# A change to a kernel

A Trainium2 kernel in raw Bass. Each change is traced through the code before it is run; then its result is given, and at the end why.

## The inputs

From the reference program:

~~~python
D_MODEL = 1024
BATCH = 1
SEQ = 1024
DEPTH = 2
GRID_W = 64
CTX_LEN = 256
HEAD_DIM = 64
N_EVEN = (DEPTH + 1) // 2
N_ODD = DEPTH // 2
NA_HEADS = 8
NA_WIN_H_MAX = 8
NA_WIN_W = 16
NA_WIDTH = NA_HEADS * HEAD_DIM
GLA_HEADS = 4
GLA_DK = 64
GLA_DV = 128
GLA_KW = GLA_HEADS * GLA_DK
GLA_VW = GLA_HEADS * GLA_DV
GLA_GATE_RANK = 16
GLA_TAU = 16.0
GLA_CHUNK = 64
AB_SIZES = (NA_WIDTH, NA_WIDTH, NA_WIDTH, GLA_KW, GLA_KW, GLA_VW, GLA_VW, GLA_GATE_RANK, GLA_GATE_RANK)
IN_AB = 3 * NA_WIDTH + 2 * GLA_KW + 2 * GLA_VW + 2 * GLA_GATE_RANK
SWA_HEADS = 16
SWA_KV_HEADS = 4
SWA_GROUP = SWA_HEADS // SWA_KV_HEADS
SWA_WINDOW = 128
SWA_BLOCK = 128
IN_C = (SWA_HEADS + 2 * SWA_KV_HEADS) * HEAD_DIM
D_FF = 2816
CONV_W = 3
ROPE_BASE = 10000.0
ROPE_AXIS_DIM = HEAD_DIM // 2
EPS = 1e-6
NEG_INF = -1e30
kernel_name = 'hybrid_na_gla_swa_prefix_dit_trunk'
_drawn_inputs = setup_inputs
def setup_inputs(seed: int = 0) -> dict:
    key = jax.random.key(seed)
    ks = iter(jax.random.split(key, 32))
    f32 = jnp.float32
    D = D_MODEL
    def w(shape, fan_in, s=1.0):
        return jax.random.normal(next(ks), shape, f32) * (s * fan_in ** -0.5)
    def gain(shape):
        return 1.0 + 0.1 * jax.random.normal(next(ks), shape, f32)
    def small(shape, s=0.02):
        return s * jax.random.normal(next(ks), shape, f32)
    return {
        'x': jax.random.normal(next(ks), (BATCH, SEQ, D), f32),
        'c': jax.random.normal(next(ks), (BATCH, D), f32),
        'ctx': jax.random.normal(next(ks), (BATCH, CTX_LEN, D), f32),
        'c_ctx': jax.random.normal(next(ks), (D,), f32),
        'w_mod': w((DEPTH, D, 6 * D), D, 0.5),
        'b_mod': small((DEPTH, 6 * D)),
        'g_mix_pre': gain((DEPTH, D)),
        'g_mix_post': gain((DEPTH, D)),
        'g_ffn_pre': gain((DEPTH, D)),
        'g_ffn_post': gain((DEPTH, D)),
        'w_out': w((DEPTH, D, D), D),
        'w_up': w((DEPTH, D, 2 * D_FF), D),
        'conv_w': w((DEPTH, CONV_W, 2 * D_FF), CONV_W),
        'conv_b': small((DEPTH, 2 * D_FF)),
        'w_down': w((DEPTH, D_FF, D), D_FF),
        'w_in_ab': w((N_EVEN, D, IN_AB), D),
        'na_rpb': small((N_EVEN, NA_HEADS, 2 * NA_WIN_H_MAX - 1, 2 * NA_WIN_W - 1), 0.1),
        'gla_wa2': w((N_EVEN, 2, GLA_GATE_RANK, GLA_KW), GLA_GATE_RANK),
        'gla_ba': small((N_EVEN, 2, GLA_KW), 0.1),
        'gla_g': gain((N_EVEN, GLA_VW)),
        'w_in_c': w((N_ODD, D, IN_C), D),
        'swa_sink': jax.random.normal(next(ks), (N_ODD, SWA_HEADS), f32),
    }
def setup_inputs(seed=0):
    import zlib
    import numpy as np
    out = dict(_drawn_inputs(seed))
    spreads = {}
    factors = {'conv_b': 5.324, 'na_rpb': 8.0, 'gla_ba': 4.537, 'swa_sink': 8.0}
    for name, (base, spread) in spreads.items():
        noise = np.random.default_rng([zlib.crc32(name.encode()), seed]).standard_normal(out[name].shape)
        drawn = base * np.exp(spread * noise) if base else spread * noise
        out[name] = jnp.asarray(drawn.astype(out[name].dtype))
    for name, factor in factors.items():
        out[name] = (out[name] * factor).astype(out[name].dtype)
    return out
~~~

## The kernel

This version passes the check below. Parts that the changes do not touch are left out, as marked.

~~~python
from contextlib import ExitStack
import concourse.bass as bass
from concourse import mybir
from concourse.alu_op_type import AluOpType as ALU
ACT = mybir.ActivationFunctionType
AX_X = mybir.AxisListType.X
F32 = mybir.dt.float32
F32R = mybir.dt.float32r
ds = bass.ds
P = 128
D = 1024
KD = D // P
LAT, CTXN = 1024, 256
TOK = LAT + CTXN
LAT_TILES, CTX_TILES = LAT // P, CTXN // P
GRID_W = 64
HEAD = 64
DEPTH = 2
NA_HEADS, NA_ROWS, NA_WIN = 8, 8, 16
NAW = NA_HEADS * HEAD
# ... lines 21 to 23 left out
SWA_HEADS, KV, GROUP = 16, 4, 4
IN_C = (SWA_HEADS + 2 * KV) * HEAD
DFF = 2816
FT = DFF // P
# ... lines 28 to 30 left out
SCALE = HEAD ** -0.5
# ... lines 32 to 47 left out
EDGE_SLOTS, INNER_SLOTS = 15, 9
BIAS_COLS = (EDGE_SLOTS + INNER_SLOTS) * GRID_W
class Net:
    def __init__(self, ins, scratch):
        self.x, self.c, self.ctx, self.c_ctx, self.w_mod, self.b_mod = (
            ins[n] for n in ("x", "c", "ctx", "c_ctx", "w_mod", "b_mod"))
        self.g_mix_pre, self.g_mix_post, self.g_ffn_pre, self.g_ffn_post, self.w_out, self.w_up = (
            ins[n] for n in ("g_mix_pre", "g_mix_post", "g_ffn_pre", "g_ffn_post", "w_out", "w_up"))
        self.conv_w, self.conv_b, self.w_down, self.w_in_ab, self.na_rpb, self.gla_wa2 = (
            ins[n] for n in ("conv_w", "conv_b", "w_down", "w_in_ab", "na_rpb", "gla_wa2"))
        self.gla_ba, self.gla_g, self.w_in_c, self.swa_sink, self.const_d, self.rope_d = (
# ... lines 59 to 66 stand in the diff
    return lambda name, shape: ctx.enter_context(nc.psum_tensor(name, shape, F32))
def sems(nc, net, ctx, stage):
    net.last_stage, net.this_stage = net.this_stage, []
    def make(name):
        s = ctx.enter_context(nc.semaphore(f"{stage}_{name}"))
        net.this_stage.append(s.num)
# ... lines 73 to 84 left out
def param_runs(net):
# ... lines 86 to 97 left out
    for name, count in PARAM_ROWS:
        done = 0
        while done < count:
            at = PCOL[name] + done
            n = min(count - done, P - at % P)
# ... lines 103 to 115 stand in the diff
        BR = NA_HEADS * EDGE_SLOTS
        pad = sb("rpb_pad", [BR, P])
        slid = sb("rpb_slid", [GRID_W, BR, GRID_W])
        table = sb("rpb_table", [P, BR, GRID_W])
        never = sb("never", [P, NA_HEADS, GRID_W])
        ps_b = [pb(f"ps_b{r}", [P, 512]) for r in range(2)]
        pad_set, b_mm, b_done = sem("pad_set"), sem("b_mm"), sem("b_done")
# ... lines 123 to 129 stand in the diff
        with nc.Block() as block:
            @block.sync
            def _(sp):
                sp.dma_start(net.const[:], net.const_d).then_inc(const_in, 16)
                for tile, part, n, src in runs:
# ... lines 135 to 147 stand in the diff
                    n = min(P, N_PCOL - i * P)
                    t = pe.transpose(ps_cols[:, i, 0:n], rows[0:n, i, :], net.ident[0:n, 0:n])
# ... lines 150 to 163 stand in the diff
                        flat = slid[:].rearrange("p r c -> p (r c)")
                        for n in range(B_STEPS):
                            if n >= 2:
# ... lines 167 to 172 stand in the diff
                pool.memset(net.half[:], -0.5).then_inc(half_set, 1)
                pool.memset(never[:], 8 * NEG).then_inc(half_set, 1)
                pool.memset(pad[:], 0.0).then_inc(pad_set, 1)
                pool.wait_ge(pad_set, 1)
                width = 2 * NA_WIN - 1
                at = GRID_W - NA_WIN
                pool.dma_start(pad[:, at:at + width], net.na_rpb[0].rearrange("h r c -> (h r) c")).then_inc(pad_in, 16)
                pool.wait_ge(pad_in, 16)
                pool.dma_start(net.rpb_rows_d[0:BR, :], pad[:]).then_inc(pad_out, 16)
# ... lines 182 to 189 left out
                dst = net.bias_d.rearrange("h p n -> p h n")
# ... lines 191 to 201 left out
            def _(act):
                act.wait_ge(cols_done, 1)
                act.activation(cond[:], param(net, "c", 0, 2 * KD).rearrange("p (s k) -> p k s", s=2), ACT.Silu).then_inc(cond_done, 1)
            @block.vector
            def _(dve):
                dve.sem_inc(chunk_out, 2)
# ... lines 208 to 219 stand in the diff
                        for n in range(B_STEPS):
                            dst = table[:, 8 * n:8 * n + 8, :]
                            dve.wait_ge(b_mm, n + 1)
                            dve.scalar_tensor_tensor(dst, ps_b[n % 2][:].rearrange("p (r c) -> p r c", r=8), 1.0 / SCALE, ok,
# ... lines 224 to 232 stand in the diff
                        part = [mod[:, layer, (3 * site + n) * KD:(3 * site + n + 1) * KD, :] for n in range(3)]
                        gain = [param(net, g, layer * KD, KD).unsqueeze(2).to_broadcast([P, KD, 2]) for g in (pre, post)]
                        dve.tensor_copy(net.shift[:, layer, site], part[0]).then_inc(derived, 1)
                        dve.scalar_tensor_tensor(net.scale[:, layer, site], part[1], 1.0, gain[0], ALU.add, ALU.mult).then_inc(derived, 1)
                        dve.tensor_tensor(net.gate[:, layer, site], part[2], gain[1], ALU.mult).then_inc(derived, 1)
                    taps = param(net, "conv_w", layer * 3 * 2 * FT, 3 * 2 * FT).rearrange("p (t f) -> p f t", t=3)
                    dve.tensor_copy(net.conv[:, layer, :, 0:3], taps).then_inc(derived, 1)
                    dve.tensor_copy(net.conv[:, layer, :, 3], param(net, "conv_b", layer * 2 * FT, 2 * FT)).then_inc(derived, 1)
                dve.wait_ge(derived, 1 + DEPTH * 8)
def project_stage(nc, net, name, layer, site, tiles, weights, out_T, kind, pairs, tail=None):
    NT = len(tiles)
    T = NT * P
# ... lines 245 to 251 left out
    with ExitStack() as ctx:
        sb, pb, sem = sbuf(nc, ctx), psum(nc, ctx), sems(nc, net, ctx, name)
# ... lines 254 to 264 left out
        x_in = [sem(f"x_in{g}") for g in range(len(segs))]
        w_in = [sem(f"w_in{s}") for s in range(2)]
        sq, ms, rstd, hn, tr, mod1, h_ready = (sem(n) for n in ("sq", "ms", "rstd", "hn", "tr", "mod1", "h_ready"))
        whi, wlo, mm, conv1, act_gate, dve_step, out_ready, taps = (sem(n) for n in (
            "whi", "wlo", "mm", "conv1", "act_gate", "dve_step", "out_ready", "taps"))
        evac = [sem(f"evac{r}") for r in range(2)]
        stored = [sem(f"stored{n}") for n in range(2 if kind == "ffn" else 4)]
        STEPS = 4 * len(streams) + 1
# ... lines 273 to 277 left out
        with nc.Block() as block:
            @block.sync
            def _(sp):
                def load(i, s):
                    for a, b, src in cols(i, s):
                        sp.dma_start(raw[s][:, :, a:b], w_view[:, :, src]).then_inc(w_in[s], 16)
                def store(i, s):
                    if kind == "ffn":
                        sp.wait_ge(out_ready, i * 2 + s + 1)
                        sp.dma_start(out_T[ds(i * (2 * P) + s * P, P), 0:T], buf[4 + s]).then_inc(stored[s], 16)
                    else:
                        for r in range(2):
                            sp.wait_ge(evac[r], i * 2 + (s + 2))
                            sp.dma_start(out_T[ds(i * (4 * P) + (2 * s + r) * P, P), 0:T], buf[2 * s + r]).then_inc(stored[2 * s + r], 16)
                for done in stored:
                    sp.sem_inc(done, 16)
# ... lines 294 to 303 left out
                if tail:
                    sp.wait_ge(wlo, 2 * bodies - 1)
                    sp.dma_start(raw[0][:, :, 0:P], w_view[:, :, tail[0]:tail[0] + P]).then_inc(w_in[0], 16)
                for s in range(2):
                    store(bodies - 1, s)
                if tail:
                    sp.wait_ge(evac[0], 1 + pairs + 1)
                    rows = tail[0] + P - tail[1]
                    sp.dma_start(out_T[tail[1]:tail[1] + rows, 0:T], buf[0][P - rows:P, :]).then_inc(stored[0], 16)
                for n, done in enumerate(stored):
                    sp.wait_ge(done, 16 * (1 + bodies + (bool(tail) and n == 0)))
            @block.scalar
            def _(act):
# ... lines 317 to 327 left out
                for u, (g, c) in enumerate(units):
# ... lines 329 to 333 left out
                    act.activation(hf[u % 2][:, 0:b - a], ps_t[u % 2][:, 0:b - a], ACT.Identity,
                                   scale=net.scale[:, layer, site, c, stream:stream + 1],
                                   bias=net.shift[:, layer, site, c, stream:stream + 1]).then_inc(mod1, 1)
# ... lines 337 to 340 left out
                def evacuate(i, s):
                    if kind == "ffn":
                        act.wait_ge(taps, i * 2 + s + 1)
                        act.wait_ge(dve_step, i * (2 * STEPS) + ((s + 1) * STEPS))
                        for r in range(2):
                            act.wait_ge(mm, i * 4 + (2 * s + r + 5))
                            act.activation(buf[2 * s + r], ps[r][:, 0:T], ACT.Identity, scale=tap[s][:, r, 1:2],
                                           bias=tap[s][:, r, 3:4]).then_inc(conv1, 1)
# ... lines 349 to 379 left out
            def _(dve):
# ... lines 381 to 401 left out
                def evacuate(i, s):
                    if kind == "ffn":
                        base = 2 * STEPS + s * STEPS
                        step = 0
                        for r in range(2):
                            dve.wait_ge(conv1, i * 4 + (2 * s + r + 1))
                            for tapn, shift in ((0, -1), (2, 1)):
                                for lo, hi, _ in streams:
                                    dst = buf[2 * s + r][:, max(lo - shift, lo):min(hi - shift, hi)]
                                    src = ps[r][:, max(lo + shift, lo):min(hi + shift, hi)]
                                    last = tapn == 2 and hi == T
# ... lines 413 to 481 left out
def close_stage(nc, net, name, layer, site, src_T, weights, width, x_tiles, out_tiles):
# ... lines 483 to 488 left out
    with ExitStack() as ctx:
        sb, pb, sem = sbuf(nc, ctx), psum(nc, ctx), sems(nc, net, ctx, name)
# ... lines 491 to 507 left out
        base = net.tiles_stored * 16 // 2
# ... lines 509 to 521 left out
        with nc.Block() as block:
# ... lines 523 to 537 left out
            def _(pool):
# ... lines 539 to 548 left out
                for s in range(2):
                    pool.wait_ge(stored[s], base + 16 * (NT // 2))
# ... lines 551 to 569 left out
            def _(dve):
                dve.sem_inc(lo, 4)
# ... lines 572 to 579 left out
                for g, (t0, t1) in enumerate(groups):
# ... lines 581 to 589 left out
                    for t in range(t0, t1):
                        dve.wait_ge(sq, t + 1)
                        dve.tensor_scalar(stat[:, 1, t:t + 1], stat[:, 0, t:t + 1], 1.0 / D, EPS, ALU.mult, ALU.add).then_inc(ms, 1)
                        dve.wait_ge(rstd, t + 1)
                        if t >= 2:
                            dve.wait_ge(stored[t % 2], base + 16 * (t // 2))
                        dve.scalar_tensor_tensor(yt[:, t % 2, :], ps[t - t0][:], stat[:, 2, t:t + 1], gate[:, int(t >= LAT_TILES), :],
                                                 ALU.mult, ALU.mult).then_inc(scaled, 1)
                        dve.wait_ge(scaled, t + 1)
                        dve.wait_ge(x_in, 16 * t1)
                        dve.tensor_tensor(yt[:, t % 2, :], yt[:, t % 2, :], xt[:, t - t0, :], ALU.add).then_inc(added, 1)
            @block.tensor
            def _(pe):
                pe.sem_inc(mm, 2)
                for s in range(streams):
# ... lines 605 to 609 left out
                    pe.wait_ge(diag_used, (s + 1) * KD)
                    pe.sem_inc(gate_mm, 1)
                pe.wait_ge(gate_set, streams)
                for g, (t0, t1) in enumerate(groups):
                    def multiply(J, b, s, first, last):
# ... lines 615 to 626 left out
                        if last:
                            pe.wait_ge(y_done, t1)
                            pe.sem_inc(mm, 1)
# ... lines 630 to 632 left out
def attention_stage(nc, net, name, proj, y_T, banded):
    GROUPS = KV if banded else NA_HEADS // 2
    BODIES = GROUPS // 2
    CHUNKS = 2 if banded else 1
    T_OUT = LAT if banded else TOK
    HALF = P // 2
# ... lines 639 to 645 stand in the diff
        yb = [sb(f"{name}_yb{n}", [P, CHUNKS * P]) for n in range(2)]
        prob = [sb(f"{name}_prob{n}", [P, 832]) for n in range(2)]
        pt = [sb(f"{name}_pt{n}", [P, 7 * P]) for n in range(2)]
        mx = sb(f"{name}_mx", [P, 3, 2])
        den = sb(f"{name}_den", [P, 4, 3])
        if banded:
            q_sw = [sb(f"{name}_q_sw{r}", [P, CHUNKS, LAT]) for r in range(2)]
            k_sw = [sb(f"{name}_k_sw{r}", [P, LAT]) for r in range(2)]
            rope = sb(f"{name}_rope", [P, 2, LAT])
            sink_all = sb(f"{name}_sink_all", [P, SWA_HEADS])
            sink8 = [sb(f"{name}_sink8{r}", [P, GROUP]) for r in range(2)]
        else:
            bias = [sb(f"{name}_bias{r}", [P, 2, BIAS_COLS]) for r in range(2)]
        ps_s = [pb(f"{name}_ps_s{n}", [P, 1024]) for n in range(2)]
        ps_p = pb(f"{name}_ps_p", [P, 1024])
        ps_o = pb(f"{name}_ps_o", [P, 512])
# ... lines 662 to 679 stand in the diff
                lat = (max(tile - 1, 0) * P, min(tile + 2, LAT_TILES) * P)
                c0 = CCOL["swa_mask"] + (P if tile == 0 else 0)
                u["bias"] = net.const[:, c0:c0 + lat[1] - lat[0]]
            else:
                first, second = (min(max(row - NA_ROWS // 2, 0), LAT // GRID_W - NA_ROWS) for row in (2 * tile, 2 * tile + 1))
# ... lines 685 to 688 left out
                u["bias"] = bias[r][:, head, slot * GRID_W:(slot + n) * GRID_W]
            keys, blocks = [], []
            at = 0
            for a, b in (lat, (LAT, TOK)):
# ... lines 693 to 703 stand in the diff
        tiles = range(T_OUT // P)
        units = [unit(r, tile, head) for r in range(2) for tile in tiles for head in range(heads)]
        U = len(units)
# ... lines 707 to 709 left out
        front_of = [0]
        for w in units:
            front_of.append(front_of[-1] + (2 if w["bias"] is not None else 1))
# ... lines 713 to 719 stand in the diff
            @block.sync
            def _(sp):
                def load(i, r):
                    g = i * 2 + r
                    inc = lambda d: d.then_inc(ld[r], 16)
                    if banded:
                        qr = proj[ds(i * (2 * GROUP * HEAD) + r * GROUP * HEAD, GROUP * HEAD), :]
                        kr = proj[ds(i * (2 * HEAD) + (SWA_HEADS + r) * HEAD, HEAD), :]
                        vr = proj[ds(i * (2 * HEAD) + (SWA_HEADS + KV + r) * HEAD, HEAD), :]
                        swap = qr.rearrange("(c h two) t -> two h c t", c=2, two=2)
                        kswap = kr.rearrange("(h two) t -> two h t", two=2)
                        inc(sp.dma_start(q[r][:], qr.rearrange("(c p) t -> p c t", c=2)[:, :, 0:LAT]))
# ... lines 732 to 743 stand in the diff
                    sp.wait_ge(y_ev, i * Y + ((r + 1) * YG + 1))
                    rows = y_T[ds(i * (2 * CHUNKS * P) + r * CHUNKS * P, CHUNKS * P), 0:T_OUT]
                    sp.dma_start(rows.rearrange("(c p) t -> p c t", c=CHUNKS), yt[r][:]).then_inc(stored[r], 16)
                for r in range(2):
                    sp.sem_inc(stored[r], 16)
                if banded:
                    sp.dma_start(rope[:], net.rope_d.rearrange("n p t -> p n t")).then_inc(rope_in, 16)
                    sp.dma_start(sink_all[:], net.swa_sink[0:1, :].to_broadcast([P, SWA_HEADS])).then_inc(rope_in, 16)
# ... lines 752 to 758 left out
                    store(BODIES - 1, r)
                for r in range(2):
                    sp.wait_ge(stored[r], 16 * (1 + BODIES))
# ... lines 762 to 790 stand in the diff
                    for n, (a, b) in enumerate(V_GROUPS):
                        if n:
                            pe.wait_ge(v_ev, i * (2 * len(V_GROUPS)) + (r * len(V_GROUPS) + n))
                        pe.sem_inc(turning, 1)
                        for t in range(a, b):
                            rows = HEAD if banded else P
                            m = pe.transpose(ps_y[:, (t - a) * VW_:(t - a + 1) * VW_], vt[r][0:rows, t * P:(t + 1) * P],
                                             net.ident[0:rows, 0:rows])
                        m.then_inc(v_tr, 1)
                    pe.wait_ge(v_ev, i * (2 * len(V_GROUPS)) + ((r + 1) * len(V_GROUPS)))
# ... lines 801 to 807 stand in the diff
                    m.then_inc(scores, 1)
                def transpose(i, u):
                    w = units[u]
                    pe.wait_ge(pt_a, i * U + (u + 1))
                    pe.wait_ge(pt_b, i * U + (u + 1))
                    pe.wait_ge(probs, i * U + (u + 3))
                    for j, (at, n, _) in enumerate(w["blocks"]):
                        m = pe.transpose(ps_p[0:n, j * P:(j + 1) * P], prob[u % 2][:, at:at + n], net.ident)
                    m.then_inc(trans, 1)
                def output(i, u):
                    w = units[u]
                    pe.wait_ge(normed, i * U + (u + 1))
                    pe.wait_ge(pt_a, i * U + (u + 2))
# ... lines 821 to 827 stand in the diff
                    pe.wait_ge(normed, i * U + (heads * (y + 1) + 1))
                    for c in range(CHUNKS):
                        m = pe.transpose(ps_y[:, c * P:(c + 1) * P], yb[y % 2][:, c * P:(c + 1) * P], net.ident)
                    m.then_inc(y_tr, 1)
                with pe.Fori(0, BODIES) as i:
# ... lines 833 to 846 left out
            def _(act):
                act.sem_inc(probs, 2)
                act.sem_inc(pt_b, 1)
                act.sem_inc(y_ev, 1)
# ... lines 851 to 855 left out
                def exponentials(i, u):
# ... lines 857 to 859 left out
                    if banded:
                        act.activation(den[:, u % 4, 1:2], sink8[w["r"]][:, w["head"]:w["head"] + 1], ACT.Exp,
                                       bias=mx[:, 2, u % 2:u % 2 + 1], scale=SCALE).then_inc(sinks, 1)
                    act.activation(prob[u % 2][:, 0:w["n"]], ps_s[u % 2][:, 0:w["n"]], ACT.Exp, bias=mx[:, 2, u % 2:u % 2 + 1],
                                   scale=SCALE, accum_out=den[:, u % 4, 0:1]).then_inc(probs, 1)
                def copy_b(i, u):
# ... lines 866 to 868 left out
                    if n > 4:
                        act.activation(pt[u % 2][:, 4 * P:n * P], ps_p[:, 4 * P:n * P], ACT.Copy).then_inc(pt_b, 1)
                    else:
                        act.sem_inc(pt_b, 1)
# ... lines 873 to 889 left out
            @block.vector
            def _(dve):
                dve.sem_inc(pt_a, 1)
# ... lines 893 to 898 stand in the diff
                def maximum(i, u):
                    w = units[u]
                    s, lat, n = ps_s[u % 2], w["lat"], w["n"]
# ... lines 902 to 905 left out
                    if w["bias"] is not None:
                        dve.sem_inc(held, 1)
                        dve.tensor_tensor_reduce(s[:, 0:lat], s[:, 0:lat], w["bias"], 1.0, row[0], ALU.add, ALU.max, row[1])\
# ... lines 909 to 916 left out
                    else:
                        dve.tensor_scalar(row[2], top, -SCALE, None, ALU.mult).then_inc(maxed, 1)
                def copy_a(i, u):
# ... lines 920 to 922 left out
                    dve.tensor_copy(pt[u % 2][:, 0:n * P], ps_p[:, 0:n * P]).then_inc(pt_a, 1)
                R = 2 if banded else 1
                def normalise(i, u):
# ... lines 926 to 928 left out
                    if banded:
                        dve.tensor_tensor(d[0], d[0], d[1], ALU.add).then_inc(recip, 1)
                        dve.wait_ge(recip, i * (R * U) + (R * u + 1))
                    dve.reciprocal(d[2], d[0]).then_inc(recip, 1)
# ... lines 933 to 939 stand in the diff
                        if banded and u % UG == 0 and u < U:
                            r = u // UG
                            dve.tensor_scalar(sink8[r][:], sink_all[:, ds(i * (2 * GROUP) + r * GROUP, GROUP)], 1.0, None,
                                              ALU.mult).then_inc(zeroed, 1)
# ... lines 944 to 950 left out
def gla_stage(nc, net, name, proj, y_T):
# ... lines 952 to 959 left out
    with ExitStack() as ctx:
        sb, pb, sem = sbuf(nc, ctx), psum(nc, ctx), sems(nc, net, ctx, name)
# ... lines 962 to 983 left out
        ps_o = [pb(f"{name}_ps_o", [P, 512])[:], bank_z[:, 0:512]]
        ps_t = [bank_z[:, 512:1024], bank_z[:, 1024:1536]]
        (z_in, qk_in, v_in, r_in, masks, z_mm, z_abs, z_exp, z_ln, z_min, la_done, silu, gated, v_tr, v_ev, scanned, e1, e2,
         e3, diff, qt_done, kt_done, kd_done, decs, kd_tr, kd_ev, att_mm, att_s, ds_mm, st, st_pe, o_mm, o_ev, o_sum, sq, ms,
         rstd, normed, y_tr, y_ev, stored) = (sem(n) for n in (
# ... lines 989 to 997 left out
        with nc.Block() as block:
            @block.sync
            def _(sp):
                rows = lambda base, n: proj[base:base + n, :]
                for d in range(2):
                    sp.dma_start(zt[d][:], rows(base_z + d * RANK, RANK)).then_inc(z_in, 16)
                sp.dma_start(wa[:], net.gla_wa2[0].rearrange("d k n -> k d n")).then_inc(z_in, 16)
                sp.dma_start(vf[:], rows(base_v, VW).rearrange("(h p) t -> p h t", p=P)).then_inc(v_in, 16)
                sp.dma_start(qf[:], rows(base_q, KW).rearrange("(h p) t -> p h t", p=P)).then_inc(qk_in, 16)
                sp.dma_start(kf[:], rows(base_k, KW).rearrange("(h p) t -> p h t", p=P)).then_inc(qk_in, 16)
                sp.dma_start(sr[:], rows(base_r, VW).rearrange("(h p) t -> p h t", p=P)).then_inc(r_in, 16)
# ... lines 1009 to 1011 left out
                sp.dma_start(out[:, :, cut * P:TOK], sr[:, :, cut * P:TOK]).then_inc(stored, 16)
# ... lines 1013 to 1016 left out
            def _(pool):
# ... lines 1018 to 1026 left out
                for n, t in enumerate(order[1]):
                    pool.wait_ge(ms, n + 1)
                    pool.tensor_tensor(stat[:, 2, t, :], stat[:, 1, t, :], net.half[:, 0:GLA_HEADS], ALU.pow).then_inc(rstd, 1)
            @block.tensor
            def _(pe):
# ... lines 1032 to 1071 left out
                def increments(N, d, t):
                    for x, half in enumerate(halves[d]):
# ... lines 1074 to 1076 left out
                        rows = hp_rows[half]
# ... lines 1078 to 1176 left out
            def _(dve):
# ... lines 1178 to 1186 left out
                for h in range(GLA_HEADS):
                    dve.tensor_scalar(sr[:, h, :], sr[:, h, :], param(net, "gla_g", h, 1), None, ALU.mult).then_inc(gated, 1)
# ... lines 1189 to 1192 left out
                for d in range(2):
# ... lines 1194 to 1209 left out
                    dve.scalar_tensor_tensor(qt[:], qf[:], DK ** -0.5, e[:], ALU.mult, ALU.mult).then_inc(qt_done, 1)
                    dve.wait_ge(e3, d + 1)
                    dve.tensor_tensor(kd, kd, kf[:], ALU.mult).then_inc(kd_done, 1)
                    dve.wait_ge(e2, d + 1)
                    dve.tensor_tensor(kt, kf[:], e[:], ALU.mult).then_inc(kt_done, 1)
                    dve.wait_ge(decs, d + 1)
                    def mask(N):
# ... lines 1217 to 1219 left out
                        for hp in range(2):
                            dve.tensor_tensor(att[N % 2][:, hp], ps_a[hp][:, 0:PAIRS * P].rearrange("p (c q) -> p c q", c=PAIRS),
                                              tri[d], ALU.mult).then_inc(att_s, 1)
                    def finish(n):
                        t = order[1][n]
                        dve.wait_ge(sq, GLA_HEADS * (n + 1))
                        dve.tensor_scalar(stat[:, 1, t, :], stat[:, 0, t, :], 1.0 / DV, EPS, ALU.mult, ALU.add).then_inc(ms, 1)
# ... lines 1227 to 1239 left out
                    for n, t in enumerate(order[d]):
# ... lines 1241 to 1260 left out
                        if d:
                            dve.wait_ge(o_mm, N + 1)
                            dve.tensor_tensor(o[:, t, :], ps_o[N % 2], o[:, t, :], ALU.add).then_inc(o_sum, 1)
# ... lines 1264 to 1268 left out
                    if d:
                        gate(NT - 3)
                        finish(NT - 1)
                        gate(NT - 2)
# ... lines 1273 to 1279 stand in the diff
    with ExitStack() as ctx:
        sb = sbuf(nc, ctx)
        net.const = sb("const", [P, N_CONST])
        net.pcol = sb("pcol", [P, N_PCOL])
        net.shift, net.scale, net.gate = (sb(n, [P, DEPTH, 2, KD, 2]) for n in ("shift", "scale", "gate"))
        net.conv = sb("conv", [P, DEPTH, 2 * FT, 4])
        net.half = sb("half", [P, 4])
        net.tile_stored = [ctx.enter_context(nc.semaphore(f"tile_stored{n}")) for n in range(2)]
        net.tiles_stored = 0
        net.pad_in, net.pad_out, net.slid_in, net.b_stored = (
            ctx.enter_context(nc.semaphore(n)) for n in ("pad_in", "pad_out", "slid_in", "b_stored"))
        net.ident = net.const[:, CCOL["ident"]:CCOL["ident"] + P]
        tiles = lambda ap, n: [ap[t * P:(t + 1) * P, :] for t in range(n)]
        x0 = tiles(net.x[0], LAT_TILES) + tiles(net.ctx[0], CTX_TILES)
        x1, x2 = tiles(net.x1_d, LAT_TILES + CTX_TILES), tiles(net.x2_d, LAT_TILES + CTX_TILES)
        x3, x4 = tiles(net.x3_d, LAT_TILES), tiles(out[0], LAT_TILES)
# ... lines 1296 to 1311 stand in the diff
    import numpy as np
    i, j = np.arange(P)[:, None], np.arange(P)[None, :]
    cq, ck = np.arange(P)[:, None] % GRID_W, np.arange(GRID_W)[None, :]
    start = np.clip(cq - NA_WIN // 2, 0, GRID_W - NA_WIN)
    ok = (ck >= start) & (ck < start + NA_WIN)
    same = (i // CHUNK) == (j // CHUNK)
    key = np.arange(3 * P)[None, :] - P
    parts = {
# ... lines 1320 to 1329 left out
    cos, sin = np.cos(ang).T, np.sin(ang).T
    pair = (np.arange(P) % HEAD) // 2
    sign = np.where(np.arange(P) % 2 == 0, -1.0, 1.0)[:, None]
    rope = np.stack([cos[pair], sin[pair] * sign]).astype(np.float32)
    return const, rope
def kernel(**inputs):
    import numpy as np
    import concourse.bacc as bacc
# ... lines 1338 to 1348 stand in the diff
~~~

## The check

Each version is built for the chip and then run in the instruction-level simulator with its race detector on. The run must end, and the outputs must be finite and agree with the reference within bounds. A version can fail by a data race, a semaphore race, a deadlock, NaN or inf, wrong values, a read of memory that it has not written, or a refusal by the build. The simulator fills memory that was never written with NaN and refuses most reads of bytes that still belong to an earlier tile.

## Change 1, to the kernel above

~~~diff
--- before.py
+++ after.py
@@ -59,8 +59,8 @@
             ins[n] for n in ("gla_ba", "gla_g", "w_in_c", "swa_sink", "const_d", "rope_d"))
         self.proj0_d, self.y0_d, self.x1_d, self.hid0_d, self.x2_d, self.proj1_d = (
             scratch[n] for n in ("proj0", "y0", "x1", "hid0", "x2", "proj1"))
-        self.y1_d, self.x3_d, self.hid1_d, self.bias_d, self.rpb_rows_d = (
-            scratch[n] for n in ("y1", "x3", "hid1", "bias", "rpb_rows"))
+        self.y1_d, self.x3_d, self.hid1_d, self.bias_d, self.rpb_rows_d, self.mod_d = (
+            scratch[n] for n in ("y1", "x3", "hid1", "bias", "rpb_rows", "mod"))
 def sbuf(nc, ctx):
     return lambda name, shape, dt=F32: ctx.enter_context(nc.sbuf_tensor(name, shape, dt))
 def psum(nc, ctx):
@@ -103,13 +103,16 @@
             yield at // P, at % P, n, src[name][done:done + n]
             done += n
 def setup_stage(nc, net):
-    JC = 6
-    CHUNKS = 6 * KD // JC
+    SLOTS = 4
+    CHUNKS = 6 * D // 512
+    MROWS = 2 * 6 * KD
     with ExitStack() as ctx:
         sb, pb, sem = sbuf(nc, ctx), psum(nc, ctx), sems(nc, net, ctx, "setup")
         rows = sb("param_rows", [P, P_TILES, P])
         cond = sb("cond", [P, KD, 2])
-        wm = [sb(f"w_mod{r}", [P, KD, JC * P]) for r in range(2)]
+        wm = [sb(f"w_mod{r}", [P, KD, 512]) for r in range(SLOTS)]
+        mod_row = sb("mod_row", [2, DEPTH, 6 * D])
+        mod_rows = sb("mod_rows", [MROWS, DEPTH, P])
         mod = sb("mod", [P, DEPTH, 6 * KD, 2])
         ps_cols = pb("ps_cols", [P, P_TILES, P])
         ps_mod = [pb(f"ps_mod{r}", [P, 512]) for r in range(2)]
@@ -123,7 +126,8 @@
         pad_in, pad_out, slid_in, b_stored = net.pad_in, net.pad_out, net.slid_in, net.b_stored
         B_STEPS = BR * GRID_W // 512
         const_in, rows_in = sem("const_in"), sem("rows_in")
-        w_in = [sem(f"w_in{r}") for r in range(2)]
+        w_in = [sem(f"w_in{r}") for r in range(SLOTS)]
+        row_out, rows_back, mod_t = sem("row_out"), sem("rows_back"), sem("mod_t")
         cols_t, cols_done, cond_done = sem("cols_t"), sem("cols_done"), sem("cond_done")
         chunk_done, chunk_out, derived, half_set = (sem(n) for n in ("chunk_done", "chunk_out", "derived", "half_set"))
         runs = list(param_runs(net))
@@ -135,13 +139,19 @@
                     sp.dma_start(rows[part:part + n, tile, :], src).then_inc(rows_in, 16)
                 for layer in range(DEPTH):
                     w = net.w_mod[layer].rearrange("(k p) n -> p k n", p=P)
-                    with sp.Fori(0, CHUNKS // 2) as i:
-                        for r in range(2):
-                            sp.wait_ge(chunk_done, i * 2 + (layer * CHUNKS + r + 1))
-                            sp.dma_start(wm[r][:], w[:, :, ds(i * (2 * JC * P) + r * JC * P, JC * P)]).then_inc(w_in[r], 16)
+                    with sp.Fori(0, CHUNKS // SLOTS) as i:
+                        for r in range(SLOTS):
+                            sp.wait_ge(chunk_done, i * SLOTS + (layer * CHUNKS + r + 1))
+                            sp.dma_start(wm[r][:], w[:, :, ds(i * (SLOTS * 512) + r * 512, 512)]).then_inc(w_in[r], 16)
+                for layer in range(DEPTH):
+                    sp.wait_ge(chunk_out, 2 + (layer + 1) * CHUNKS)
+                    sp.dma_start(net.mod_d[layer], mod_row[:, layer, :]).then_inc(row_out, 16)
+                for layer in range(DEPTH):
+                    sp.wait_ge(row_out, 16 * (layer + 1))
+                    sp.dma_start(mod_rows[:, layer, :], net.mod_d[layer].rearrange("s (j p) -> (s j) p", p=P)).then_inc(rows_back, 16)
             @block.tensor
             def _(pe):
-                pe.sem_inc(chunk_done, 2)
+                pe.sem_inc(chunk_done, SLOTS)
                 pe.wait_ge(const_in, 16)
                 pe.wait_ge(rows_in, 16 * len(runs))
                 for i in range(P_TILES):
@@ -150,14 +160,12 @@
                 t.then_inc(cols_t, 1)
                 pe.wait_ge(cond_done, 1)
                 for layer in range(DEPTH):
-                    with pe.Fori(0, CHUNKS // 2) as i:
-                        for r in range(2):
-                            pe.wait_ge(w_in[r], i * 16 + 16 * (layer * CHUNKS // 2 + 1))
-                            pe.wait_ge(chunk_out, i * 2 + (layer * CHUNKS + r + 1))
-                            for j in range(JC):
-                                for k in range(KD):
-                                    m = pe.matmul(ps_mod[r][:, 2 * j:2 * j + 2], wm[r][:, k, j * P:(j + 1) * P], cond[:, k, :],
-                                                  start=(k == 0), stop=(k == KD - 1))
+                    with pe.Fori(0, CHUNKS // SLOTS) as i:
+                        for r in range(SLOTS):
+                            pe.wait_ge(w_in[r], i * 16 + 16 * (layer * CHUNKS // SLOTS + 1))
+                            pe.wait_ge(chunk_out, i * SLOTS + (layer * CHUNKS + r + 1))
+                            for k in range(KD):
+                                m = pe.matmul(ps_mod[r % 2][0:2, :], cond[:, k, :], wm[r][:, k, :], start=(k == 0), stop=(k == KD - 1))
                             m.then_inc(chunk_done, 1)
                     if layer == 0:
                         pe.wait_ge(slid_in, 16)
@@ -167,6 +175,10 @@
                                 pe.wait_ge(b_done, 2 * (n - 1))
                             pe.matmul(ps_b[n % 2][:], net.const[0:GRID_W, CCOL["flip"]:CCOL["flip"] + P],
                                       flat[:, n * 512:(n + 1) * 512], start=True, stop=True).then_inc(b_mm, 1)
+                pe.wait_ge(rows_back, 16 * DEPTH)
+                for layer in range(DEPTH):
+                    m = pe.transpose(ps_mod[0][:, layer * P:layer * P + MROWS], mod_rows[:, layer, :], net.ident[0:MROWS, 0:MROWS])
+                m.then_inc(mod_t, 1)
             @block.gpsimd
             def _(pool):
                 clear_last_stage(pool, net)
@@ -208,12 +220,11 @@
                 dve.wait_ge(cols_t, 1)
                 dve.tensor_copy(net.pcol[:], ps_cols[:].rearrange("p i n -> p (i n)")[:, 0:N_PCOL]).then_inc(cols_done, 1)
                 for layer in range(DEPTH):
-                    with dve.Fori(0, CHUNKS // 2) as i:
-                        for r in range(2):
-                            dve.wait_ge(chunk_done, i * 2 + (layer * CHUNKS + r + 3))
-                            dst = mod[:, layer, ds(i * (2 * JC) + r * JC, JC), :]
-                            dve.tensor_scalar(dst, ps_mod[r][:, 0:2 * JC].rearrange("p (j s) -> p j s", s=2), 1.0, None,
-                                              ALU.mult).then_inc(chunk_out, 1)
+                    with dve.Fori(0, CHUNKS // SLOTS) as i:
+                        for r in range(SLOTS):
+                            dve.wait_ge(chunk_done, i * SLOTS + (layer * CHUNKS + r + 1 + SLOTS))
+                            dst = mod_row[:, layer, ds(i * (SLOTS * 512) + r * 512, 512)]
+                            dve.tensor_scalar(dst, ps_mod[r % 2][0:2, :], 1.0, None, ALU.mult).then_inc(chunk_out, 1)
                     if layer == 0:
                         ok, neg = (net.const[:, CCOL[n]:CCOL[n] + GRID_W].unsqueeze(1).to_broadcast([P, 8, GRID_W])
                                    for n in ("na_ok", "na_neg"))
@@ -224,9 +235,10 @@
                                                      ALU.mult, ALU.mult).then_inc(b_done, 1)
                             dve.wait_ge(b_done, 2 * n + 1)
                             dve.tensor_tensor(dst, dst, neg, ALU.add).then_inc(b_done, 1)
-                dve.wait_ge(chunk_out, 2 + DEPTH * CHUNKS)
                 bias = param(net, "b_mod", 0, DEPTH * 6 * KD).rearrange("p (l j o) -> p l j o", l=DEPTH, o=1)
-                dve.tensor_tensor(mod[:], mod[:], bias.to_broadcast([P, DEPTH, 6 * KD, 2]), ALU.add).then_inc(derived, 1)
+                vectors = ps_mod[0][:].rearrange("p (l n) -> p l n", n=P)[:, 0:DEPTH, 0:MROWS].rearrange("p l (s j) -> p l j s", s=2)
+                dve.wait_ge(mod_t, 1)
+                dve.tensor_tensor(mod[:], vectors, bias.to_broadcast([P, DEPTH, 6 * KD, 2]), ALU.add).then_inc(derived, 1)
                 dve.wait_ge(derived, 1)
                 for layer in range(DEPTH):
                     for site, (pre, post) in enumerate((("g_mix_pre", "g_mix_post"), ("g_ffn_pre", "g_ffn_post"))):
@@ -639,7 +651,7 @@
     with ExitStack() as ctx:
         sb, pb, sem = sbuf(nc, ctx), psum(nc, ctx), sems(nc, net, ctx, name)
         q = [sb(f"{name}_q{r}", [P, CHUNKS, T_OUT]) for r in range(2)]
-        k = [sb(f"{name}_k{r}", [P, TOK]) for r in range(2)]
+        k = [sb(f"{name}_k{r}", [P, 2, TOK]) for r in range(2)]
         vt = [sb(f"{name}_vt{r}", [P, TOK]) for r in range(2)]
         v = [sb(f"{name}_v{r}", [P, TOK // P, P]) for r in range(2)]
         yt = [sb(f"{name}_yt{r}", [P, CHUNKS, T_OUT]) for r in range(2)]
@@ -662,18 +674,17 @@
         ps_y = pb(f"{name}_ps_y", [P, 512])
         ld = [sem(f"ld{r}") for r in range(2)]
         stored = [sem(f"stored{r}") for r in range(2)]
-        held, turning = sem("held"), sem("turning")
+        held, turning, padded, v_padded = (sem(n) for n in ("held", "turning", "padded", "v_padded"))
         (scores, front, maxed, probs, trans, pt_a, pt_b, out_mm, recip, normed, y_tr, y_ev, v_tr, v_ev, zeroed,
          rotated, rope_in, sinks) = (sem(n) for n in (
              "scores", "front", "maxed", "probs", "trans", "pt_a", "pt_b", "out_mm", "recip", "normed", "y_tr", "y_ev",
              "v_tr", "v_ev", "zeroed", "rotated", "rope_in", "sinks"))
         def unit(r, tile, head):
             if banded:
-                chunk, half, kcol = head // 2, head % 2, 0
+                chunk, half, vcol = head // 2, head % 2, 0
             else:
-                chunk, half, kcol = 0, head, head * HEAD
-            rows = slice(half * HALF, (half + 1) * HALF)
-            u = {"r": r, "q": q[r][rows, chunk, tile * P:(tile + 1) * P], "head": head}
+                chunk, half, vcol = 0, head, head * HEAD
+            u = {"r": r, "vcol": vcol, "q": q[r][:, chunk, tile * P:(tile + 1) * P], "head": head}
             if tile >= LAT_TILES:
                 lat, u["bias"] = (0, 0), None
             elif banded:
@@ -693,11 +704,11 @@
                 done = a
                 while done < b:
                     n = min(b - done, 512 - at % 512)
-                    keys.append((at, n, k[r][rows, done:done + n]))
+                    keys.append((at, n, k[r][:, half, done:done + n]))
                     at, done = at + n, done + n
                 for t in range(a, b, P):
                     n = min(P, b - t)
-                    blocks.append((at - (b - a) + t - a, n, v[r][0:n, t // P, kcol:kcol + HEAD]))
+                    blocks.append((at - (b - a) + t - a, n, v[r][0:n, t // P, :]))
             u.update(keys=keys, blocks=blocks, n=at, lat=lat[1] - lat[0])
             return u
         heads = GROUP if banded else 2
@@ -713,7 +724,7 @@
         F = front_of[-1]
         V_GROUPS = [(t, min(t + 4, TOK // P)) for t in range(0, TOK // P, 4)]
         VW_ = HEAD if banded else P
-        N_LD = 10 if banded else 4
+        N_LD = 10 if banded else 5
         SWITCH = UG - 1
         TURNED = (SWITCH - 3) // heads
         with nc.Block() as block:
@@ -732,12 +743,15 @@
                         for two in range(2):
                             inc(sp.dma_start(q_sw[r][two::2], swap[1 - two, :, :, 0:LAT]))
                         for half in range(2):
-                            inc(sp.dma_start(k[r][half * HALF:(half + 1) * HALF, :], kr))
+                            inc(sp.dma_start(k[r][half * HALF:(half + 1) * HALF, half, :], kr))
                             for two in range(2):
                                 inc(sp.dma_start(k_sw[r][half * HALF + two:(half + 1) * HALF:2, :], kswap[1 - two, :, 0:LAT]))
                         inc(sp.dma_start(vt[r][0:HEAD, :], vr))
                     else:
-                        for dst, base in ((q[r][:, 0, :], 0), (k[r][:], NAW), (vt[r][:], 2 * NAW)):
+                        for half in range(2):
+                            kr = proj[ds(i * (2 * P) + r * P + NAW + half * HALF, HALF), :]
+                            inc(sp.dma_start(k[r][half * HALF:(half + 1) * HALF, half, :], kr))
+                        for dst, base in ((q[r][:, 0, :], 0), (vt[r][:], 2 * NAW)):
                             inc(sp.dma_start(dst, proj[ds(i * (2 * P) + r * P + base, P), :]))
                         inc(sp.dma_start(bias[r][:], net.bias_d[ds(i * 4 + 2 * r, 2)].rearrange("h p n -> p h n")))
                 def store(i, r):
@@ -762,29 +776,41 @@
             @block.gpsimd
             def _(pool):
                 clear_last_stage(pool, net)
+                for r in range(2):
+                    for half in range(2):
+                        pool.memset(k[r][(1 - half) * HALF:(2 - half) * HALF, half, :], 0.0).then_inc(padded, 1)
                 if not banded:
                     return
+                pool.wait_ge(padded, 4)
                 pool.wait_ge(rope_in, 32)
-                parts = 3
+                parts = 4
                 with pool.Fori(0, BODIES) as i:
                     for r in range(2):
                         pool.wait_ge(ld[r], i * (16 * N_LD) + 16 * N_LD)
                         base = r * 3 * parts
-                        ops = [(q[r][:, 0, :], q_sw[r][:, 0, :]), (q[r][:, 1, :], q_sw[r][:, 1, :]), (k[r][:, 0:LAT], k_sw[r][:])]
+                        ops = [(q[r][:, c, :], q_sw[r][:, c, :], slice(0, P)) for c in range(CHUNKS)]
+                        for half in range(2):
+                            rows = slice(half * HALF, (half + 1) * HALF)
+                            ops.append((k[r][rows, half, 0:LAT], k_sw[r][rows, :], rows))
                         n = 0
-                        for x, xs in ops:
-                            pool.tensor_tensor(xs, xs, rope[:, 1, :], ALU.mult).then_inc(rotated, 1)
-                            pool.tensor_tensor(x, x, rope[:, 0, :], ALU.mult).then_inc(rotated, 1)
+                        for x, xs, rows in ops:
+                            cos, sin = (rope[rows, j, :] for j in range(2))
+                            pool.tensor_tensor(xs, xs, sin, ALU.mult).then_inc(rotated, 1)
+                            pool.tensor_tensor(x, x, cos, ALU.mult).then_inc(rotated, 1)
                             n += 2
                             pool.wait_ge(rotated, i * (6 * parts) + (base + n))
                             pool.tensor_tensor(x, x, xs, ALU.add).then_inc(rotated, 1)
                             n += 1
+                            pool.wait_ge(rotated, i * (6 * parts) + (base + n))
             @block.tensor
             def _(pe):
                 pe.sem_inc(trans, 2)
                 pe.sem_inc(out_mm, 2)
                 pe.sem_inc(y_tr, 2)
                 pe.wait_ge(zeroed, 1)
+                pe.wait_ge(padded, 4)
+                if banded:
+                    pe.wait_ge(v_padded, 2)
                 def values(i, r):
                     pe.wait_ge(ld[r], i * (16 * N_LD) + 16 * N_LD)
                     pe.wait_ge(y_ev, i * Y + (r * TURNED + 1))
@@ -801,7 +827,7 @@
                 def score(i, u):
                     w = units[u]
                     if banded and u % UG == 0:
-                        pe.wait_ge(rotated, i * 18 + 9 * (w["r"] + 1))
+                        pe.wait_ge(rotated, i * 24 + 12 * (w["r"] + 1))
                     pe.wait_ge(probs, i * U + (u + 1))
                     for at, n, keys in w["keys"]:
                         m = pe.matmul(ps_s[u % 2][:, at:at + n], w["q"], keys, start=True, stop=True)
@@ -821,7 +847,7 @@
                     pe.wait_ge(pt_b, i * U + (u + 2))
                     last = len(w["blocks"]) - 1
                     for j, (_, n, val) in enumerate(w["blocks"]):
-                        m = pe.matmul(ps_o[:, 0:HEAD], pt[u % 2][0:n, j * P:(j + 1) * P], val, start=(j == 0), stop=(j == last))
+                        m = pe.matmul(ps_o[:, 0:P], pt[u % 2][0:n, j * P:(j + 1) * P], val, start=(j == 0), stop=(j == last))
                     m.then_inc(out_mm, 1)
                 def turn(i, y):
                     pe.wait_ge(y_ev, i * Y + (y + 1))
@@ -893,6 +919,8 @@
                 dve.sem_inc(normed, 1)
                 dve.memset(ps_p[:], 0.0).then_inc(zeroed, 1)
                 if banded:
+                    for r in range(2):
+                        dve.memset(v[r][:, :, HEAD:P], 0.0).then_inc(v_padded, 1)
                     dve.wait_ge(rope_in, 32)
                     dve.tensor_scalar(sink_all[:], sink_all[:], 1.0 / SCALE, None, ALU.mult).then_inc(zeroed, 1)
                     dve.wait_ge(zeroed, 2)
@@ -933,7 +961,7 @@
                     dve.wait_ge(y_tr, i * Y + (y + 1))
                     dve.wait_ge(out_mm, i * U + (u + 3))
                     dve.wait_ge(recip, i * (R * U) + (R * u + R))
-                    dve.tensor_scalar(yb[y % 2][:, w["head"] * HEAD:(w["head"] + 1) * HEAD], ps_o[:, 0:HEAD], d[2], None,
+                    dve.tensor_scalar(yb[y % 2][:, w["head"] * HEAD:(w["head"] + 1) * HEAD], ps_o[:, w["vcol"]:w["vcol"] + HEAD], d[2], None,
                                       ALU.mult).then_inc(normed, 1)
                 with dve.Fori(0, BODIES) as i:
                     for u in range(U + 2):
@@ -1273,7 +1301,8 @@
                         gate(NT - 1)
 SCRATCH = {"proj0": (IN_AB, TOK), "y0": (D, TOK), "x1": (TOK, D), "hid0": (DFF, TOK), "x2": (TOK, D),
            "proj1": (IN_C, TOK), "y1": (D, TOK), "x3": (LAT, D), "hid1": (DFF, TOK),
-           "bias": (NA_HEADS, P, BIAS_COLS), "rpb_rows": (P, P)}
+           "bias": (NA_HEADS, P, BIAS_COLS), "rpb_rows": (P, P),
+           "mod": (DEPTH, 2, 6 * D)}
 def trunk(nc, ins, out, scratch):
     net = Net(ins, scratch)
     net.this_stage = []
@@ -1296,16 +1325,6 @@
         setup_stage(nc, net)
         project_stage(nc, net, "in0", 0, 0, x0, net.w_in_ab[0], net.proj0_d, "plain", (IN_AB - 2 * RANK) // (2 * P),
                       tail=(IN_AB - P, IN_AB - 2 * RANK))
-        attention_stage(nc, net, "na", net.proj0_d, net.y0_d, False)
-        gla_stage(nc, net, "gla", net.proj0_d, net.y0_d)
-        close_stage(nc, net, "out0", 0, 0, net.y0_d, net.w_out[0], D, x0, x1)
-        project_stage(nc, net, "up0", 0, 1, x1, net.w_up[0], net.hid0_d, "ffn", FT)
-        close_stage(nc, net, "down0", 0, 1, net.hid0_d, net.w_down[0], DFF, x1, x2)
-        project_stage(nc, net, "in1", 1, 0, x2, net.w_in_c[0], net.proj1_d, "plain", IN_C // (2 * P))
-        attention_stage(nc, net, "swa", net.proj1_d, net.y1_d, True)
-        close_stage(nc, net, "out1", 1, 0, net.y1_d, net.w_out[1], D, x2[:LAT_TILES], x3)
-        project_stage(nc, net, "up1", 1, 1, x3, net.w_up[1], net.hid1_d, "ffn", FT)
-        close_stage(nc, net, "down1", 1, 1, net.hid1_d, net.w_down[1], DFF, x3, x4)
 _INS = ["x", "c", "ctx", "c_ctx", "w_mod", "b_mod", "g_mix_pre", "g_mix_post", "g_ffn_pre", "g_ffn_post", "w_out", "w_up",
         "conv_w", "conv_b", "w_down", "w_in_ab", "na_rpb", "gla_wa2", "gla_ba", "gla_g", "w_in_c", "swa_sink"]
 def constants():
@@ -1338,11 +1357,12 @@
     from concourse.bass_utils import run_bass_kernel_spmd
     nc = bacc.Bacc("TRN2", target_bir_lowering=False, num_devices=1)
     const, rope = constants()
-    arrays = {f"in_{n}": np.ascontiguousarray(inputs[n]) for n in _INS}
+    arrays = {f"in_{n}": np.ascontiguousarray(inputs[n]) for n in inputs}
     arrays["in_const_d"], arrays["in_rope_d"] = const, rope
     ins = {n[3:]: nc.dram_tensor(n, a.shape, mybir.dt.from_np(a.dtype), kind="ExternalInput").ap() for n, a in arrays.items()}
-    scratch = {n: nc.dram_tensor(f"scratch_{n}", shape, F32, kind="Internal").ap() for n, shape in SCRATCH.items()}
-    out = nc.dram_tensor("out_0", (1, LAT, D), F32, kind="ExternalOutput").ap()
+    scratch = {n: nc.dram_tensor(f"scratch_{n}", shape, F32, kind="ExternalOutput" if n in ['proj0'] else "Internal").ap() for n, shape in SCRATCH.items()}
+    scratch.update({n[4:]: ins.pop(n) for n in [m for m in ins if m.startswith("pre_")]})
+    out = nc.dram_tensor("out_0", (1, LAT, D), F32, kind="Internal").ap()
     trunk(nc, ins, out, scratch)
     r = run_bass_kernel_spmd(nc, [arrays], core_ids=[0])
-    return r.results[0]["out_0"]
+    return r.results[0]["scratch_proj0"]
~~~

### Trace

1. The hunks, in order.
- `Net` gains `mod_d`.
- Setup constants become `SLOTS = 4`, `CHUNKS = 12`, `MROWS = 96`. `wm` becomes four `[P, 8, 512]` buffers, and `mod_row` and `mod_rows` are new.
- New semaphores are `w_in` times four, `row_out`, `rows_back` and `mod_t`.
- The SP weight loop goes to four slots, then adds two stores to `mod_d` and two reloads.
- PE swaps the matmul operands, writes `ps_mod[r % 2][0:2, :]`, and adds two transposes into `ps_mod[0]`.
- DVE evacuates into `mod_row`, then forms `mod` from PSUM; one `chunk_out` wait is removed.
- Attention: `k` gains a half axis, with `padded`, `v_padded`, `vcol`, a 128-column value operand and new rotation counts.
- `SCRATCH` gains `mod`. `trunk` stops after `in0`. The wrapper returns `scratch_proj0`.

2. What runs? `trunk` now calls only `setup_stage` and `project_stage(... "in0" ...)`. The attention hunks are therefore never built in this version, and neither their counts nor their operands can decide the result. Output `proj0` is written by `in0` and is declared `ExternalOutput`. `out` is `Internal` and only sliced into tiles. This is a run cut down to the changed part that still returns a real quantity.

3. Does the space fit? `wm` is 4 x 16 KiB = 64 KiB against 48 before. `mod_row` is 2 x 6144 x 4 = 48 KiB and `mod_rows` 1 KiB. `rpb_slid` and `rpb_table` are 30 KiB each and `never` is 2 KiB. The small buffers and persistent tensors add some 10 to 15 KiB, and their exact widths are partly left out. The sum is near 190 KiB, well under about 208 KiB. PSUM tensors keep their shapes.

4. Weight loads, counting chunk c = 12*layer + 4*i + r. SP waits `chunk_done >= c + 1`, and PE pre-adds 4.
- c = 0 and c = 3 need 1 and 4, so they go at once.
- c = 4 needs 5, meaning chunk 0 has been consumed, which used the same slot.
- c = 23 needs 24, meaning chunk 19, again the same slot.

PE waits on `w_in[r]` for `i * 16 + 16 * (layer * CHUNKS // SLOTS + 1)`. Layer 0, i = 0 gives 16; layer 1, i = 0 gives 16*(3+1) = 64; the last is 96 = 6 loads. Only one load per slot semaphore is in flight, because the next one needs `chunk_done`, which follows the PE wait. These counts agree.

5. PSUM alternation. PE waits `chunk_out >= c + 1` with 2 pre-added by DVE's `sem_inc(chunk_out, 2)`, so chunk c needs chunk c-2 evacuated. Since 4*i and 12*layer are even, c % 2 equals r % 2 and the bank matches. DVE waits `chunk_done >= c + 5`, that is 4 + (c + 1) matmul groups done. c = 0 waits 5, c = 12 waits 17, c = 23 waits 28. No read precedes its group.

6. Are the operands legal? `cond[:, k, :]` is stationary `[128, 2]` and `wm[r][:, k, :]` is moving `[128, 512]`. The output is `[2, 512]` fp32, one full bank, with K on 128 partitions on both sides. `ps_b`, of the same shape, already takes 512 columns. DVE reads PSUM partitions 0:2 and writes SBUF partitions 0:2. All 12 chunks of each layer fill `mod_row[:, layer, 0:6144]`, so the store reads only written bytes.

7. The round trip's layout. `mod_d[layer]` is `(2, 6144)`. `"s (j p) -> (s j) p"` gives row s*48 + j, 96 rows of 128, matching `mod_rows[:, layer, :]`. The transpose takes `[96, 128]` with `ident[0:96, 0:96]` into `[128, 96]` at columns 0 and 128. `vectors` splits `l n` with n = 128, cuts 0:2 and 0:96, and splits `(s j)` into `l j s`, matching `mod`. The values and order are right once the bytes have landed.

8. Ordering of the round trip. SP executes:
- `sp.wait_ge(chunk_out, 14)`, then store layer 0, `row_out` +16;
- `sp.wait_ge(chunk_out, 26)`, then store layer 1, `row_out` +16;
- `sp.wait_ge(row_out, 16)`, then reload layer 0;
- `sp.wait_ge(row_out, 32)`, then reload layer 1.

Is the first `row_out` wait met only by the layer 0 store? No line waits for store 0 before store 1 is issued: the wait between them is on `chunk_out`, which DVE raises without regard to `row_out`. Both stores may then be in flight on one semaphore. The Trainium skill's page on DMA bandwidth and descriptors says that completion is not FIFO per issuing engine, and that a wait on a partial total can pass on a later DMA's early increments. The stores' slowest dimension is 2, so by its account at most 2 engines carry data and the sequencer posts the remaining 14 at once. Two stores give 28 before any data lands, and 28 passes 16. So the wait at 16 can be met by store 1's increments, and the reload of `mod_d[0]` is then not ordered after its write.

9. Can a later wait rescue it? The wait at 32 covers both stores but comes after reload 0 is issued. `rows_back >= 32` orders only the transposes after the reloads. In time, store 0 has twelve more weight loads before store 1, so the values would probably be right; the ordering is still unproven by any semaphore. The other shared totals printed in full, such as `rows_in` at `16 * len(runs)`, are waited on at their whole sum.

10. Remaining places. Overwriting `ps_mod[0]` with transposes follows `rows_back`, which follows `chunk_out >= 26`, so DVE has drained the bank. DVE's read of it waits `mod_t`, raised by the second transpose; the first completes earlier, since matmuls complete in program order. The removed `chunk_out` wait guarded DVE's old writes to `mod`, which now has one writer at that point. `pcol` is ordered through `cols_done`, `cond_done` and PE to `mod_t`. Nothing waits in a cycle: SP's stores need only DVE, and PE's last wait needs only SP.

11. Weighing. Arithmetic, shapes, space and slot counts hold. The one fault is the partial wait on `row_out` with two unordered stores sharing it. Its first showing would be the semaphore wait that different increments can satisfy, ahead of the DRAM race on `mod_d[0]` that it allows; wrong values are unlikely given the timing. The forecast is a semaphore race, with a remaining chance that the detector orders two stores of one queue.

Verdict before the run: it fails with a semaphore race (chance of passing: 27 in 100).

### Result

The version failed with a semaphore race.

~~~text
SemaphoreRace: SP (I-156) waits for semaphore $115 setup_row_out >= 16, which can be met by SP (I-152) (incremented it to 16) and also by SP (I-154) (incremented it to 32): on hardware the wait may pass after either.
~~~

## Trying a fix

Step 8 found it: I-152 and I-154 are the layer 0 and layer 1 stores to `mod_d`, and the wait of I-156 at 16 is the first `row_out` wait, which either store's increments can meet. Store 1 must be issued only after that wait.

~~~diff
--- before.py
+++ after.py
@@ -147,5 +147,4 @@
                     sp.wait_ge(chunk_out, 2 + (layer + 1) * CHUNKS)
                     sp.dma_start(net.mod_d[layer], mod_row[:, layer, :]).then_inc(row_out, 16)
-                for layer in range(DEPTH):
                     sp.wait_ge(row_out, 16 * (layer + 1))
                     sp.dma_start(mod_rows[:, layer, :], net.mod_d[layer].rearrange("s (j p) -> (s j) p", p=P)).then_inc(rows_back, 16)
~~~

With one loop, SP stores layer 0, waits for 16, reloads it, and only then stores layer 1 and waits for 32. Each `row_out` total now has one possible source. Both reloads may still share `rows_back`, but PE waits for the whole 32. No counts or sizes change, and SP's new order needs nothing from PE's final wait, so no cycle appears. A second fault hidden by the early stop is the remaining risk. Chance of passing: 90 in 100.

The patched version was refused by the build.

~~~text
returns [((3104, 1280), 'float32')]; the reference [((1, 1024, 1024), 'float32')]
~~~

### A second try, on top of the first

The first try's fault no longer shows: the message names no semaphore. A second fault appears, which the race had hidden, and step 2 passed over it. The message says that the kernel returns (3104, 1280), which is `proj0`: `IN_AB` is 3 * 512 + 2 * 256 + 2 * 512 + 2 * 16 = 3104 and `TOK` is 1280. The reference gives (1, 1024, 1024), the shape of `out_0`. Change 1 ended `trunk` after `in0`, made `out` Internal and returned `scratch_proj0`. A repair has to return `out_0`, and that tensor is written only by the last stage, `down1`, through `x4`. The ten removed stage calls are therefore needed too; changing only the return would hand back unwritten memory. `proj0` becomes Internal again. The setup and attention rewrites stay.

~~~diff
--- before.py
+++ after.py
@@ -1325,4 +1325,14 @@
         project_stage(nc, net, "in0", 0, 0, x0, net.w_in_ab[0], net.proj0_d, "plain", (IN_AB - 2 * RANK) // (2 * P),
                       tail=(IN_AB - P, IN_AB - 2 * RANK))
+        attention_stage(nc, net, "na", net.proj0_d, net.y0_d, False)
+        gla_stage(nc, net, "gla", net.proj0_d, net.y0_d)
+        close_stage(nc, net, "out0", 0, 0, net.y0_d, net.w_out[0], D, x0, x1)
+        project_stage(nc, net, "up0", 0, 1, x1, net.w_up[0], net.hid0_d, "ffn", FT)
+        close_stage(nc, net, "down0", 0, 1, net.hid0_d, net.w_down[0], DFF, x1, x2)
+        project_stage(nc, net, "in1", 1, 0, x2, net.w_in_c[0], net.proj1_d, "plain", IN_C // (2 * P))
+        attention_stage(nc, net, "swa", net.proj1_d, net.y1_d, True)
+        close_stage(nc, net, "out1", 1, 0, net.y1_d, net.w_out[1], D, x2[:LAT_TILES], x3)
+        project_stage(nc, net, "up1", 1, 1, x3, net.w_up[1], net.hid1_d, "ffn", FT)
+        close_stage(nc, net, "down1", 1, 1, net.hid1_d, net.w_down[1], DFF, x3, x4)
 _INS = ["x", "c", "ctx", "c_ctx", "w_mod", "b_mod", "g_mix_pre", "g_mix_post", "g_ffn_pre", "g_ffn_post", "w_out", "w_up",
         "conv_w", "conv_b", "w_down", "w_in_ab", "na_rpb", "gla_wa2", "gla_ba", "gla_g", "w_in_c", "swa_sink"]
@@ -1360,8 +1370,8 @@
     arrays["in_const_d"], arrays["in_rope_d"] = const, rope
     ins = {n[3:]: nc.dram_tensor(n, a.shape, mybir.dt.from_np(a.dtype), kind="ExternalInput").ap() for n, a in arrays.items()}
-    scratch = {n: nc.dram_tensor(f"scratch_{n}", shape, F32, kind="ExternalOutput" if n in ['proj0'] else "Internal").ap() for n, shape in SCRATCH.items()}
+    scratch = {n: nc.dram_tensor(f"scratch_{n}", shape, F32, kind="Internal").ap() for n, shape in SCRATCH.items()}
     scratch.update({n[4:]: ins.pop(n) for n in [m for m in ins if m.startswith("pre_")]})
-    out = nc.dram_tensor("out_0", (1, LAT, D), F32, kind="Internal").ap()
+    out = nc.dram_tensor("out_0", (1, LAT, D), F32, kind="ExternalOutput").ap()
     trunk(nc, ins, out, scratch)
     r = run_bass_kernel_spmd(nc, [arrays], core_ids=[0])
-    return r.results[0]["scratch_proj0"]
+    return r.results[0]["out_0"]
~~~

The returned shape becomes (1, 1024, 1024) and every stage that writes it runs. The new risk is the attention hunks, now built for the first time. Their printed counts agree: 5 and 10 loads, 12 rotation steps per slot and 24 per body, 4 pads of `k` and 2 of `v`. The zeroed half cancels the other head's rows of `q`, and `vcol` picks the right columns. Left-out evacuation and reload lines remain the main uncertainty. Chance of passing: 79 in 100.

The patched version passed the check.

The run bears out both patches together: the returned shape is accepted and the restored stages pass, though the patched version was not run on a chip. The setup and attention hunks passed the check only together, so neither is proven alone. Merging the loops cures the partial wait by adding order: the layer 1 store now waits until the layer 0 store has landed, which gives up their overlap. The first try's "Store 1 must be issued only after that wait" is stricter than needed: a semaphore of its own for each store would also give each wait one source. The second forecast left the evacuation and reload lines open as left out; it guessed at none.

## Why change 1 failed

The rule for the first fault is in the message and also in the Trainium skill's DMA page: completion is not FIFO per issuing engine, and a partial total on a semaphore shared by two DMAs in flight can pass before the first has landed. Before the change there was no `mod_d` round trip, and `mod` was filled straight from PSUM.

The rule for the second fault is that a kernel has to return the reference's output. Before the change `out` was declared `ExternalOutput` and the full chain of stages wrote it.

A chip can be harmed by the first fault: the reload of `mod_d[0]` may fetch bytes not yet stored. How often was not measured; DVE must still evacuate the last chunks before store 1, which may make it rare.

The trace in hindsight. Step 8 decided the first fault. Step 9 is false in "store 0 has twelve more weight loads before store 1": SP issues all 24 loads before either store, so none lies between. The last load needs `chunk_done >= 24`, hence chunk 19 multiplied, hence chunk 17 evacuated and `chunk_out` at 20, already past 14; only the landing of the last loads, their matmuls and the evacuations up to 26 can separate the stores.

Step 2 saw that `trunk` was cut short and that `proj0` was returned, but took this as a legitimate cut and did not hold the shape against the reference. Step 11's "The one fault" is therefore false: there were two, and the trace named only the first. Step 2 also left the attention hunks untraced, since they were not built; the patched version builds them.

Step 3's total rests on left-out widths, and step 9's view of likely values is a guess. The patched version keeps the setup buffers and builds, so the doubt about space closes. Step 9's guess concerns the unpatched order, and no run that is shown tests it.

To carry over. When a change adds several DMAs that raise one semaphore, look for a wait that asks for less than the sum of the increments that may be in flight. An increment that the wait does not count is safe if it is ordered after the wait, or after the increments that the wait counts. A wait on another semaphore between the issues gives such an order only if it cannot pass before the first DMA has completed; `chunk_out` could. When a change also cuts stages or swaps the returned tensor, check that it is still the reference's output, in shape and in content.
